# A change to a kernel

A Trainium2 kernel in raw Bass. Each change is traced through the code before it is run; then its result is given, and at the end why.

## The inputs

From the reference program:

~~~python
D_MODEL = 1024
BATCH = 1
SEQ = 512
DEPTH = 1
POOL_WINDOWS = (2, 4, 8, 16)
POOL_GROUPS = len(POOL_WINDOWS)
POOL_GROUP_DIM = D_MODEL // 16
POOL_WIDTH = POOL_GROUPS * POOL_GROUP_DIM
ATTN_PATTERNS = ((128, 1), (512, 4), (2048, 16))
N_ATTN_GROUPS = len(ATTN_PATTERNS)
HEAD_DIM = 64
HEADS_PER_GROUP = 4
N_ATTN_HEADS = N_ATTN_GROUPS * HEADS_PER_GROUP
ATTN_WIDTH = N_ATTN_HEADS * HEAD_DIM
ATTN_OUT_WIDTH = HEADS_PER_GROUP * HEAD_DIM
ROPE_THETA = 10000.0
BLOCK = 128
N_BRANCHES = 2
IN_WIDTH = POOL_WIDTH + 3 * ATTN_WIDTH + N_BRANCHES * D_MODEL
D_FF = ((8 * D_MODEL // 3 + 255) // 256) * 256
N_MOD = 9
EPS = 1e-6
DEPTH_2 = 2
N_MIXERS = 2
N_CONV_LAYERS = (DEPTH_2 + N_MIXERS - 1) // N_MIXERS
N_ATTN_LAYERS = DEPTH_2 // N_MIXERS
CONV_WIDTH = 3
N_HEADS = 16
KV_LATENT = 128
N_IDX_HEADS = 8
IDX_DIM = 64
TOPK_MAX = 256
Q_BLOCK = 128
ATTN_IN_WIDTH = N_HEADS * KV_LATENT + KV_LATENT + N_IDX_HEADS * IDX_DIM + IDX_DIM + N_IDX_HEADS
N_BUCKETS = 32
def setup_inputs(seed=0):
    out = dict(first_inputs(seed))
    for name, value in second_inputs(seed + 1).items():
        if name != "x":
            out[name + "_2"] = value
    return out
def setup_inputs(seed=0):
    import zlib
    import numpy as np
    out = dict(_drawn_inputs(seed))
    spreads = {}
    factors = {'g_norm_ffn1': 4.297,
     'g_norm_mix': 4.205,
     'pool_scale': 2.729,
     'g_norm_ffn2': 4.483,
     'kv_norm_g_2': 8.0,
     'kidx_ln_g_2': 8.0,
     'kidx_ln_b_2': 8.0,
     'router_bg_2': 6.78,
     'router_be_2': 8.0}
    for name, (base, spread) in spreads.items():
        noise = np.random.default_rng([zlib.crc32(name.encode()), seed]).standard_normal(out[name].shape)
        drawn = base * np.exp(spread * noise) if base else spread * noise
        out[name] = __import__('jax').numpy.asarray(drawn.astype(out[name].dtype))
    for name, factor in factors.items():
        out[name] = (out[name] * factor).astype(out[name].dtype)
    return out
~~~

## The kernel

This version passes the check below. Parts that the changes do not touch are left out, as marked.

~~~python
from contextlib import ExitStack
import numpy as np
import concourse.bass as bass
from concourse import mybir
F32 = mybir.dt.float32
I32 = mybir.dt.int32
U32 = mybir.dt.uint32
F32R = mybir.dt.float32r
ALU = mybir.AluOpType
ACT = mybir.ActivationFunctionType
AXX = mybir.AxisListType.X
P = 128
SEQ = 512
D = 1024
KT = D // P
# ... lines 16 to 88 left out
        for half in range(2):
# ... lines 90 to 102 left out
        self.eng, self.sem, self.n = eng, sem, 0
# ... lines 104 to 108 left out
def build(nc, A, out):
    with ExitStack() as ctx:
# ... lines 111 to 113 left out
        def sem(name):
            if name not in _sems:
                _sems[name] = ctx.enter_context(nc.semaphore(name))
            return _sems[name]
        H = sb("H", [P, KT, SEQ])
        HT = H[:].rearrange("p k s -> p (k s)").rearrange("p (t d) -> p t d", t=TT)
        with nc.sbuf_tensor("U", [P, KT, SEQ], F32) as U:
            pass
        SEL = sb("picked", [P, TT, PAIRS], F32R)
# ... lines 123 to 155 left out
        before = keep[:, CC["before"]:CC["before"] + P]
        counting = keep[:, CC["count"]:CC["count"] + 2 * MAX_TURNS]
        lane = keep[:, CC["lane"]:CC["lane"] + P]
        invf = keep[:, CC["invf"]:CC["invf"] + 1]
        fold = keep[:, CC["fold"]:CC["fold"] + 32]
        turn_sign = keep[:, CC["turn"]:CC["turn"] + 1]
        def area(at, *shape):
            n = int(np.prod(shape))
            assert at + n <= 28544, (at, shape)
            v = arena[:, at:at + n]
            if len(shape) == 2:
                v = v.rearrange("p (a b) -> p a b", a=shape[0])
            if len(shape) == 3:
                v = v.rearrange("p (a b c) -> p a b c", a=shape[0], b=shape[1])
            return v
        def rounded(at, a, b):
            assert at + a * b <= 28544
            return parts[:, at:at + a * b].rearrange("p (a b) -> p a b", a=a)
        def col(name, i=0):
            return par[:, PC[name] + i:PC[name] + i + 1]
        spread = nc.dram_tensor("bias_spread", [P, HEADS2, 640], F32, kind="Internal").ap()
        scratch = nc.dram_tensor("bias_rows", [HEADS2, 640], F32, kind="Internal").ap()
        lnrows = nc.dram_tensor("ln_rows", [8, D], F32, kind="Internal").ap()
        xtok = area(0, TT, D)
        G = area(0, FT, SEQ)
        AC = area(11264, 2, 2, 256)
        AROW = area(11264, 2, 512)
        CZ = area(8192, KT, 32)
        UP = (rounded(12288, KT, SEQ), rounded(16384, KT, SEQ))
# ... lines 185 to 190 stand in the diff
        WHM = rounded(14432, 3, CHUNK)
        WHG = rounded(20576, 1, CHUNK)
        WHO = rounded(22624, 1, CHUNK)
        WHQ = rounded(2048, 3, CHUNK)
        Q = area(0, 6, SEQ)
        K = area(3072, 6, SEQ)
        MG = area(0, KT, SEQ)
        V = area(6144, 3, TT, 256)
        S1 = area(9216, 4, 768)
        PT1 = area(12288, 2, 768)
        PB = area(9216, 2, 528)
        PS2 = area(10272, 2, 528)
        PS4 = area(11328, 2, 528)
        PRC = area(12384, 2, SEQ)
        PD = area(13408, 2, SEQ)
        GT = area(14432, 16, SEQ)
        cosT = area(22624, SEQ)
        sinT = area(23136, SEQ)
        band = area(23648, CLASSES, SEQ)
        mod4 = area(25696, P)
        wpool = area(25952, 2, P)
        YA = area(26208, 2, SEQ)
        YP = area(27232, 2, SEQ)
        RT = area(26208, 2, SEQ)
        RT2 = area(9216, SEQ)
        TB = area(26624, 3, SEQ)
        posi = arena[:, 26624:26624 + SEQ].bitcast(I32)
# ... lines 218 to 221 left out
        BC = area(3080, KT, SEQ)
        XTH = rounded(0, TT, D)
        XTL = rounded(12288, KT, SEQ)
        OH = rounded(20480, TT, P)
        OH32 = OH.bitcast(F32)
        EQ = area(20992, 2, TT, P)
        BEFORE = rounded(21504, 1, P)[:, 0]
        ONES = rounded(21632, 1, P)[:, 0]
# ... lines 230 to 232 left out
        EAZ = rounded(23552 + 832, 7, 64)
        EA = EAZ[:, 3:7]
        NUMBER = rounded(21760, 1, EXPERTS)[:, 0]
        YH = rounded(23552, 2, 512)
        YL = rounded(24576, 2, 512)
        XG = area(25600, D)
        OHT = rounded(26624, 1, SEQ)[:, 0]
# ... lines 240 to 354 left out
        for j in range(4):
            for which, at in enumerate((1024, 2048, 0)):
                stream_a.append((tall(A["conv_w_in"], at + 256 * j, 256), KT, 256,
                                 ("conv_c", "conv_h", "conv_b")[which], 2 * j + 2))
        outs(stream_a, "conv_out", A["conv_w_out"], KT)
# ... lines 360 to 386 left out
        for which in "ab":
            for n, slot in enumerate(slots[which]):
# ... lines 389 to 398 left out
        for name, which, ns in [
# ... lines 400 to 407 left out
                ("conv_out", "a", range(first["conv_out"], first["conv_out"] + 4)),
# ... lines 409 to 413 left out
        tiles_at, n_ = {}, 0
        for name, m in (("ffn0", KT), ("ffn0_out", 2 * FT), ("mix", KT), ("mix_out", KT), ("ffn1", KT), ("ffn1_out", 2 * FT),
                        ("conv", KT), ("conv_out", KT), ("dsa_q", TT),
                        ("dsa_out", 2 * HEADS2)):
            tiles_at[name] = n_
# ... lines 419 to 462 left out
        def landed(eng, which, n, more=0):
            eng.wait_ge(sem(f"w_{slots[which][n]}"), 16 * count[which][n] + more)
        ATT = dict(mm=16, s=16, max=16, e=16, ri=16, p=16, tp=8, pt=8, pv=16, y=8)
        OUTS = ("ffn0_out", "mix_out", "ffn1_out", "conv_out", "dsa_out")
        block = ctx.enter_context(nc.Block())
        def first_turn(eng, layer):
            return eng.value_load(plan[0:1, 0:1], min_val=QUADS, max_val=MAX_TURNS) if layer else 0
        def last_turn(eng, layer):
            low = (layer + 1) * QUADS - 1
            return eng.value_load(plan[0:1, 1:2], min_val=low, max_val=(layer + 1) * MAX_TURNS - 1)
        @block.sync
        def _(sp):
            def load(which, n):
                src, nk, cols, _, _ = streams[which][n]
                slot = slots[which][n]
                if isinstance(src, list):
                    for piece, c0, c1 in src:
                        sp.dma_start(wview(slot, nk, cols)[:, :, c0:c1], piece).then_inc(sem(f"w_{slot}"), 16)
                    return
                sp.dma_start(wview(slot, nk, cols), src).then_inc(sem(f"w_{slot}"), 16)
            def rows_of(layer, j, e):
                w = ("exp_w1", "exp_w3", "exp_w2")[j]
                one = A[w][layer, e:e + 1] if isinstance(e, int) else A[w][layer, bass.ds(e, 1)]
                return one.rearrange("a (p k) n -> p (a k) n", p=P)
            def matrix(layer, j, i, e):
                dst = W13[i][:, j].rearrange("p (k n) -> p k n", k=KT) if j < 2 else W2[i]
                sp.dma_start(dst, rows_of(layer, j, e)).then_inc(sem(f"w_e{3 * i + j}"), 16)
            def row_half(layer, i, f, e, ready):
                sp.dma_start(W2[i][:, f], rows_of(layer, 2, e)[:, f]).then_inc(sem(ready), 16)
            def first_rows_whole():
                sp.nop().then_inc(sem("w_first"), 32)
            def ahead(layer, e):
                for j in range(2):
                    sp.dma_start(AHEAD[:, j].rearrange("p (k n) -> p k n", k=KT), rows_of(layer, j, e)).then_inc(sem("w_ahead"), 16)
            for n in range(len(stream_a)):
                if n == 2:
                    sp.dma_start(xtok, A["x"].rearrange("a (t p) d -> p (a t) d", p=P)).then_inc(sem("x_in"), 16)
                if freed["a"][n]:
                    s, v = freed["a"][n]
                    sp.wait_ge(sem(s), v)
                load("a", n)
# ... lines 504 to 512 stand in the diff
                    matrix(layer, slot % 2, slot // 2, slot // 2)
# ... lines 514 to 519 stand in the diff
                first_rows_whole()
                sp.wait_ge(sem("resid_tp"), 4 * layer + 4)
                ahead(layer, QUAD)
                sp.wait_ge(sem("moe_plan"), layer + 1)
                def quad(q, ended):
                    for i in range(1, QUAD):
                        for j in range(2):
                            sp.wait_ge(sem("turn_ab"), ended * 2 + (1 + i // 2))
                            matrix(layer, j, i, q * QUAD + i)
                    sp.wait_ge(sem("turn_y"), ended * 2 + 2)
                    whole = QUAD if not isinstance(q, int) else 2
                    for i in range(whole):
                        matrix(layer, 2, i, q * QUAD + i)
                    if whole == QUAD:
                        first_rows_whole()
                        return
                    for f, ready in enumerate(("w_first", None)):
                        for i in range(2, QUAD):
                            row_half(layer, i, f, q * QUAD + i, ready or f"w_e{3 * i + 2}")
                with sp.Fori(1, QUADS - 1) as q:
                    quad(q, sp.value_load(FREED[0:1, bass.ds(q, 1)], min_val=0, max_val=2 * MAX_TURNS - 2))
                    for j in range(2):
                        sp.wait_ge(sem(f"w_e{j}"), q * 16 + 16 * (1 + QUADS * layer))
                    ahead(layer, q * QUAD + QUAD)
                quad(QUADS - 1, sp.value_load(FREED[0:1, QUADS - 1:QUADS], min_val=0, max_val=2 * MAX_TURNS - 2))
                if layer == 0:
                    last = last_turn(sp, 0)
                    for n in range(len(stream_b)):
                        if n < 4:
                            sp.wait_ge(sem("turn_ab"), last * 2 + 2)
                        else:
                            s, v = freed["b"][n]
                            sp.wait_ge(sem(s), v)
                        load("b", n)
            pieces = [(t, slice(0, D)) for t in range(3)] + [(3, slice(0, 512)), (3, slice(512, D))]
            for i, (t, C) in enumerate(pieces):
                sp.wait_ge(sem("final"), i + 1)
                sp.dma_start(out[0, P * t:P * t + P, C], HT[:, t, C]).then_inc(sem("stored"), 16)
            sp.wait_ge(sem("stored"), 80)
        @block.gpsimd
        def _(pool):
# ... lines 561 to 577 left out
            pool.wait_ge(sem("side_out"), 1)
# ... lines 579 to 617 left out
            for layer in range(2):
                pool.wait_ge(sem("moe_plan"), layer + 1)
                with pool.Fori(1, QUADS) as q:
                    ended = pool.value_load(FREED[0:1, bass.ds(q, 1)], min_val=0, max_val=2 * MAX_TURNS - 2)
                    pool.wait_ge(sem("w_ahead"), q * 32 + 32 * (QUADS - 1) * layer)
# ... lines 623 to 625 left out
                if layer:
# ... lines 627 to 630 left out
                else:
# ... lines 632 to 645 left out
                    for i in range(HEADS2, 4 * HEADS2):
                        qb, h = i // HEADS2, i % HEADS2
                        n = (qb + 1) * P
                        if i >= HEADS2 + 3:
                            pool.wait_ge(sem("att_max"), ATT["max"] + i - 2)
# ... lines 651 to 662 left out
        def _(act):
# ... lines 664 to 667 left out
            def evac(dst, src, s):
                A_(dst, src, ACT.Copy).then_inc(sem(s), 1)
# ... lines 670 to 686 left out
            def tile_high(dst, src):
                A_(dst, src, ACT.Copy).then_inc(sem("t_high"), 1)
            def out_high(name, kts, rhs, dst, ready, norm_no=None, staged=False):
                n = 2 * -(-kts // 4)
                for q in range(n):
                    if name == "mix_out" and q == 1:
                        pass
                    elif q or name == "mix_out":
                        weights_high(split_at[name] + q)
                    if (kts > KT or q < n // 2) and (q or not staged):
                        if kts > KT and q >= 2:
                            act.wait_ge(sem(name + "_used"), q - 1)
                        k0 = 4 * (q % (n // 2))
                        for k in range(k0, min(k0 + 4, kts)):
                            if q < n // 2:
                                ready(k)
                            tile_high(dst[0][:, out_slot(name, q) + k - k0], rhs(k))
                    if name == "mix_out" and q == 1:
                        weights_high(split_at[name] + q)
                    if q == n // 2 + 1 and norm_no is not None:
                        squares(norm_no, range(4))
# ... lines 708 to 711 left out
            def norm(i, shift, split=False):
# ... lines 713 to 730 left out
                for k in range(KT):
# ... lines 732 to 734 left out
                    if split:
                        A_(UP[0][:, k], U[:, k], ACT.Identity, bias=shift(k)).then_inc(sem("t_high"), 1)
                        continue
                    A_(U[:, k], U[:, k], ACT.Identity, bias=shift(k)).then_inc(sem("u"), 1)
                    if k:
                        act.wait_ge(sem("u"), k)
                        tile_high(UM[0][:, k - 1], U[:, k - 1])
                if i == 1:
                    act.wait_ge(sem("u"), KT)
                    tile_high(UM[0][:, KT - 1], U[:, KT - 1])
            def ffn(i):
# ... lines 746 to 763 left out
                act.wait_ge(sem("t_low"), tiles_at[f"ffn{i}"] + KT)
                for k in range(4):
                    act.wait_ge(sem("ffn_g"), base + k + 1)
                    tile_high(STAGE[0][:, k], G[:, k])
# ... lines 768 to 772 left out
                out_high(f"ffn{i}_out", FT, lambda k: G[:, k], UP, ready, 1 + 2 * i, True)
# ... lines 774 to 791 left out
                A_(UQ[0][:, :, P * t:P * t + P], U[:, :, P * t:P * t + P], ACT.Copy).then_inc(sem("t_high"), 1)
# ... lines 793 to 913 left out
            evac(LROW[0:64], bank[7][0:64, 64:64 + P], "side_out")
# ... lines 915 to 921 left out
            def halves_swapped(r, src):
                if r >= 2:
                    act.wait_ge(sem("rope"), r - 1)
                for at in range(0, P, 32):
                    A_(bank[4 + r % 2][at:at + 32, :], src[at ^ 32:(at ^ 32) + 32, :], ACT.Copy)
            for m in range(MIX):
                act.wait_ge(sem("mix_tile"), m + 1)
                src = bank[m % 4][:]
                if 6 <= m < 18:
                    halves_swapped(m - 6, bank[m % 4])
                if m < 4:
                    evac(V[:, 0, m], src[:, 0:256], "mix_evac")
                elif m < 6:
                    evac(PB[:, m - 4, 16:528], src, "mix_evac")
                elif m < 12:
                    act.wait_ge(sem("tables"), 2)
                    evac(Q[:, m - 6], src, "mix_evac")
                elif m < 18:
                    evac(K[:, m - 12], src, "mix_evac")
                else:
                    evac(V[:, 1:3, m - 18], src.rearrange("p (g n) -> p g n", g=2), "mix_evac")
# ... lines 943 to 951 left out
            def exponential(p):
                for s in range(2):
                    u = 2 * p + s
                    act.wait_ge(sem("att_max"), u + 1)
# ... lines 956 to 963 left out
                act.wait_ge(sem("att_tp"), p + 1)
                act.wait_ge(sem("att_pv"), 2 * p)
                for s in range(2):
                    st.did(A_(PT1[:, s, 0:512], bank[4 + s][:], ACT.Copy))
                A_(PT1[:, :, 512:768], bank[6][:].rearrange("p (s n) -> p s n", s=2), ACT.Copy).then_inc(sem("att_pt"), 1)
            exponential(0)
            branch_gate(0)
            scaled(0)
            for p in range(1, 8):
                exponential(p)
                branch_gate(2 * p - 1)
                scaled(p)
                turned(p - 1)
                if p < 7:
                    weights_high(split_at["gates"] + p + 1)
                branch_gate(2 * p)
            turned(7)
            branch_gate(15)
            out_high("mix_out", KT, lambda k: MG[:, k], UP_MIX, lambda k: act.wait_ge(sem("merged"), k + 1), 2)
            weights_high(split_at["ffn1"])
            weights_high(split_at["ffn1"] + 1)
            norm(2, lambda k: mod[:, 48 + k:49 + k], True)
            ffn(1)
            for i in range(2):
                weights_high(split_at["conv"] + i)
            norm(3, lambda k: epsc[:, 2:3], True)
# ... lines 990 to 996 stand in the diff
                evac(HT[:, g // 2, 512 * (g % 2):512 * (g % 2) + 512], bank[6 + g % 2][:], "side_out")
            for d in range(KT):
                act.wait_ge(sem("conv_c"), d + 1)
                if d >= 2:
                    act.wait_ge(sem("conv_u"), d - 1)
# ... lines 1002 to 1012 stand in the diff
            weights_high(split_at["dsa_qi"])
            weights_high(split_at["dsa_qi"] + 1)
            weights_high(split_at["dsa_q"])
            act.wait_ge(sem("var"), 1)
            A_(DS[:, 216:224], DS[:, 192:200], ACT.Sqrt).then_inc(sem("sdev"), 1)
            for t in range(4):
                act.wait_ge(sem("qi_mm"), t + 1)
                evac(QI[:, t], bank[t][:], "qi")
                if t == 1:
                    weights_high(split_at["dsa_q"] + 1)
            def query(h):
                act.wait_ge(sem("dsa_q"), h + 1)
                A_(Q2[:, h], query_bank(h)[:], ACT.Copy, scale=-LATENT ** -0.5).then_inc(sem("q2"), 1)
            query(0)
            query(1)
            act.wait_ge(sem("kv_tp"), 1)
            evac(CKVT, bank[6][:], "kvt")
            act.wait_ge(sem("kv_tp"), 2)
            evac(KIT, bank[7][:], "kvt")
            m = 0
            for qb in range(1, TT):
                for h in range(IDX_HEADS):
                    act.wait_ge(sem("idx_mm"), m + 1)
                    if m >= 2:
                        act.wait_ge(sem("idx_acc"), m - 1)
                    A_(IR[:, m % 2, 0:(qb + 1) * P], bank[m % 4][:, 0:(qb + 1) * P], ACT.Relu,
# ... lines 1039 to 1045 left out
            for i in range(len(units) + 3):
                if i < len(units):
                    n = (units[i][0] + 1) * P
                    act.wait_ge(sem("att_max"), ATT["max"] + i + 1)
                    A_(S2[:, i % 4, 0:n], S2[:, i % 4, 0:n], ACT.Exp, scale=-1.0, bias=DS[:, i:i + 1],
                       accum_out=DS[:, 64 + i:65 + i]).then_inc(sem("att_e"), 1)
                if 0 <= i - 1 < len(units):
                    u = i - 1
                    n = (units[u][0] + 1) * P
                    act.wait_ge(sem("att_ri"), ATT["ri"] + u + 1)
                    A_(S2[:, u % 4, 0:n], S2[:, u % 4, 0:n], ACT.Copy, scale=DS[:, 128 + u:129 + u])\
                        .then_inc(sem("att_p"), 1)
                if i >= 3:
                    u = i - 3
                    n = (units[u][0] + 1) * P
                    if u % 2 == 0:
                        act.wait_ge(sem("att_tp"), ATT["tp"] + u + 1)
                        if u >= 8:
                            act.wait_ge(sem("att_pv"), ATT["pv"] + u // 4 - 1)
# ... lines 1065 to 1068 left out
            act.wait_ge(sem("att_tp"), ATT["tp"] + 64)
            out_high("dsa_out", HEADS2, lambda k: Q2[:, k], UP,
                     lambda k: act.wait_ge(sem("att_y"), ATT["y"] + 13 + k // 4))
# ... lines 1072 to 1074 left out
        def _(dve):
# ... lines 1076 to 1124 left out
            def tile_low(m, pair, at, src):
                dve.wait_ge(sem("t_high"), m + 1)
                TTn(pair[1][:, at], src, pair[0][:, at].bitcast(F32), ALU.subtract).then_inc(sem("t_low"), 1)
            def out_low(name, kts, rhs, pair, first_half, presum=None, idle={}, half_at=None, staged=False):
                n = 2 * -(-kts // 4)
                m = tiles_at[name]
                for q in range(n):
                    if q in idle:
                        idle[q]()
                    if q == (half_at or n // 2 + 1):
                        first_half()
                    if q:
                        weights_low(split_at[name] + q)
                    if name != "mix_out" and (kts > KT or q < n // 2):
                        k0 = 4 * (q % (n // 2))
                        for k in range(k0, min(k0 + 4, kts)):
                            if q or not (staged or name == "dsa_out"):
                                tile_low(m, pair, out_slot(name, q) + k - k0, rhs(k))
                            m += 1
                    if presum is not None and q == min(n // 2 + 2, n - 1):
                        dve.wait_ge(sem("squares"), 8 * presum - 4)
                        st.did(TTn(U[:, 0], U[:, 0], U[:, 1], ALU.add))
                        st.did(TTn(U[:, 2], U[:, 2], U[:, 3], ALU.add))
                        st.wait()
                        TTn(U[:, 0], U[:, 0], U[:, 2], ALU.add).then_inc(sem("presum"), 1)
# ... lines 1150 to 1154 left out
            def norm(i, gain, parts_of=None, shift=None):
                roots(i)
                dve.wait_ge(sem("rstd"), i + 1)
                def rest(k):
                    dve.wait_ge(sem("t_high"), tiles_at[parts_of] + k + 1)
                    high_part = UP[0][:, k].bitcast(F32)
                    if shift is None:
                        i = TTn(UP[1][:, k], U[:, k], high_part, ALU.subtract)
                    else:
                        i = STT(out=UP[1][:, k], in0=U[:, k], scalar=shift(k), in1=high_part,
# ... lines 1165 to 1173 left out
            def ffn(i):
# ... lines 1175 to 1189 left out
                def pair(c, it, s_next):
                    n = 3 if c in (0, 10) else 2
                    for s in range(2):
# ... lines 1193 to 1198 left out
                        if c == 10 and s == 0:
                            for k in range(4):
                                tile_low(tiles_at[f"ffn{i}_out"] + k, STAGE, k, G[:, k])
# ... lines 1202 to 1224 left out
                out_low(f"ffn{i}_out", FT, lambda k: G[:, k], UP,
                        lambda: gated_add(f"ffn{i}_out", 6, 16 * i, 0), 1 + 2 * i,
                        {4: modulation} if i else {2: angles, 4: modulation}, staged=True)
# ... lines 1228 to 1238 left out
            def deep_add(j, t, half, src):
                n = 4 * j + (4 + t if half else t) + 1
                h = HT[:, t, 512 * half:512 * half + 512]
                STT(out=h, in0=h, scalar=ALPHA, in1=src, op0=ALU.mult, op1=ALU.add).then_inc(sem("ht"), 1)
# ... lines 1243 to 1356 left out
            for k in range(KT):
                dve.wait_ge(sem("t_high"), tiles_at["ffn0"] + k + 1)
                STT(out=UP[1][:, k], in0=U[:, k], scalar=mod[:, k:k + 1], in1=UP[0][:, k].bitcast(F32),
# ... lines 1360 to 1365 left out
            for k in range(KT):
# ... lines 1367 to 1370 left out
                tile_low(tiles_at["mix"] + k, UM, k, U[:, k])
# ... lines 1372 to 1389 left out
            def masked(p):
# ... lines 1391 to 1404 left out
                for s in range(2):
# ... lines 1406 to 1408 left out
                    nc.vector.tensor_reduce(small[:, u:u + 1], S1[:, u % 4], AXX, ALU.max, negate=True)\
                        .then_inc(sem("att_max"), 1)
# ... lines 1411 to 1431 left out
            for d in range(KT):
# ... lines 1433 to 1437 left out
                st.wait()
                TTn(MG[:, d], MG[:, d], RT2[:], ALU.add).then_inc(sem("merged"), 1)
                if d == 1:
                    weights_low(split_at["mix_out"])
                if d:
                    tile_low(tiles_at["mix_out"] + d - 1, UP_MIX, d - 1, MG[:, d - 1])
            tile_low(tiles_at["mix_out"] + KT - 1, UP_MIX, KT - 1, MG[:, KT - 1])
            out_low("mix_out", KT, lambda k: MG[:, k], UP_MIX, lambda: gated_add("mix_out", 2, 8, 0), 2)
            weights_low(split_at["ffn1"])
            gated_add("mix_out", 2, 8, 1)
            weights_low(split_at["ffn1"] + 1)
            norm(2, lambda k: gains[:, 16 + k:17 + k], "ffn1", lambda k: mod[:, 48 + k:49 + k])
            ffn(1)
            weights_low(split_at["conv"])
            gated_add("ffn1_out", 6, 16, 1)
            weights_low(split_at["conv"] + 1)
            norm(3, lambda k: col("g_final", k), "conv")
            weights_low(split_at["conv"] + 2)
            st.did(nc.vector.memset(CU[:, :, 0:2], 0.0))
            st.wait()
            for d in range(KT):
                b3 = 3 * (d % 2)
                cu, cv = CU[:, d % 2], CV[:, d % 2]
                dve.wait_ge(sem("conv_cg"), d + 1)
                dve.wait_ge(sem("conv_h"), d + 1)
                TTn(cu[:, 2:SEQ + 2], bank[b3 + 1][:], CG[:, d % 2], ALU.mult).then_inc(sem("conv_u"), 1)
                dve.wait_ge(sem("conv_u"), d + 1)
# ... lines 1465 to 1470 stand in the diff
                dve.wait_ge(sem("conv_b"), d + 1)
                TTn(BC[:, d], bank[b3 + 2][:], cv, ALU.mult).then_inc(sem("conv_bc"), 1)
                if d % 2 and d < 7:
                    weights_low(split_at["conv"] + 3 * (d // 2 + 1) + 2)
            def deep_out(name, n, j, half, tiles=range(TT)):
# ... lines 1476 to 1482 stand in the diff
            def moe(l):
                dve.wait_ge(sem("rows"), 16 * 12)
                T4 = range(TT)
                r = RK
                best, first_of, best1, best2 = r[:, 0:4], r[:, 4:8], r[:, 8:12], r[:, 12:16]
                oh12, back = r[:, 20:52].rearrange("p (t e) -> p t e", t=TT), r[:, 52:60]
                negm, gden, dif, ex = r[:, 64:68], r[:, 68:72], r[:, 72:76], r[:, 76:80]
                w0, w1, d0, d1 = WT[:, 0:4], WT[:, 4:8], PICK[:, 0:4], PICK[:, 4:8]
                cnt, top4, turns, cum, ones16 = r[:, 144:208], r[:, 208:224], r[:, 224:240], r[:, 240:256], r[:, 256:272]
                whole = r[:, 272:288].bitcast(I32)
                at_quad, before_it = r[:, 528:528 + MAX_TURNS], r[:, 624:624 + MAX_TURNS]
                el, oh, tie, oh1, oh2, rest8 = [r[:, at:at + 32].rearrange("p (t e) -> p t e", t=TT)
                                                for at in (336, 368, 400, 432, 464, 496)]
                E0, E1, tmp = [r[:, at:at + 256].rearrange("p (t n) -> p t n", t=TT) for at in (528, 1792, 1536)]
                past = r[:, 1280:1280 + MAX_TURNS * QUADS].rearrange("p (i q) -> p i q", i=MAX_TURNS)
                pairs = lambda v: v.rearrange("p t (g e) -> p t g e", g=GROUPS)
                over_e = lambda v: v.unsqueeze(3).broadcast_to([P, TT, GROUPS, PER_GROUP])
                over_g = lambda v: v.unsqueeze(2).broadcast_to([P, TT, GROUPS, PER_GROUP])
                over_8 = lambda v: v.unsqueeze(2).broadcast_to([P, TT, 8])
                back4 = back.unsqueeze(1).broadcast_to([P, TT, 8])
                def leading(values, top, hot):
                    seq(TTn(tie, values, over_8(top), ALU.is_equal))
                    seq(TTn(tie, tie, back4, ALU.mult))
                    seq(nc.vector.tensor_reduce(first_of, tie, AXX, ALU.max))
                    seq(TTn(hot, back4, over_8(first_of), ALU.is_equal))
                st.did(TSc(back, counting[:, 0:8], -1.0, 8.0, ALU.mult, ALU.add))
# ... lines 1509 to 1658 left out
            def row_rests(t):
                dve.wait_ge(sem("kv_mm"), t + 1)
                dve.wait_ge(sem("t_high"), tiles_at["dsa_q"] + t + 1)
# ... lines 1662 to 1747 left out
            for i in range(len(units) + 8):
                if i < len(units):
# ... lines 1750 to 1752 left out
                    dve.wait_ge(sem("att_mm"), ATT["mm"] + i + 1)
                    if i >= 4:
                        dve.wait_ge(sem("att_tp"), ATT["tp"] + i - 3)
# ... lines 1756 to 1759 left out
                    nc.vector.tensor_tensor_reduce(S, bank[i % 2][:, 0:n], added, 1.0, 3.0e38,
                                                   ALU.add, ALU.min, DS[:, i:i + 1]).then_inc(sem("att_max"), 1)
                if 0 <= i - 1 < len(units):
                    u = i - 1
                    dve.wait_ge(sem("att_e"), ATT["e"] + u + 1)
                    nc.vector.reciprocal(DS[:, 128 + u:129 + u], DS[:, 64 + u:65 + u]).then_inc(sem("att_ri"), 1)
                if i >= 3 and i % 2 == 0 and i - 3 < len(units):
                    u = i - 3
                    n = (units[u][0] + 1) * P
                    dve.wait_ge(sem("att_tp"), ATT["tp"] + u + 1)
                    if u >= 8:
                        dve.wait_ge(sem("att_pv"), ATT["pv"] + u // 4 - 1)
                    nc.vector.tensor_copy(probs(u), bank[3][:, 0:n].rearrange("p (j q) -> p j q", q=P))\
                        .then_inc(sem("turned_odd"), 1)
                for g in given_at(i - 1):
                    qb, h = units[4 * g]
                    dve.wait_ge(sem("att_pv"), ATT["pv"] + g + 1)
                    nc.vector.tensor_copy(Q2[:, h:h + 4, qb * P:qb * P + P],
                                          bank[4 + g % 2][:].rearrange("p (h q) -> p h q", h=4)).then_inc(sem("att_y"), 1)
                    if g == 14:
                        for k in range(4):
                            tile_low(tiles_at["dsa_out"] + k, UP, out_slot("dsa_out", 0) + k, Q2[:, k])
# ... lines 1782 to 1784 left out
            out_low("dsa_out", HEADS2, lambda k: Q2[:, k], UP, lambda: deep_out("dsa_out", 4, 2, 0), half_at=6)
# ... lines 1786 to 1788 left out
        def _(pe):
# ... lines 1790 to 1851 left out
            def passes(o, w, cols, x, first_, last_):
                for n, (a, b) in enumerate(((w[0], x[0]), (w[0], x[1]), (w[1], x[0]))):
# ... lines 1854 to 1856 left out
            def ffn(i):
                a, b, g, base, s0 = sem("ffn_a"), sem("ffn_b"), sem("ffn_g"), FT * i, split_at[f"ffn{i}"]
                def pair(c, r, it):
                    for s in range(2):
# ... lines 1861 to 1864 left out
                        if it is None and r == s == 0:
                            tiles = [(which, k) for which in range(2) for k in range(KT)]
                            for which, k in sorted(tiles, key=lambda v: v[1]) if i else tiles:
                                if i == 0 and k == 0:
                                    pe.wait_ge(sem("w_low"), s0 + which + 1)
                                pe.wait_ge(sem("t_low"), tiles_at[f"ffn{i}"] + k + 1)
                                x = passes(bank[which][:], both(s0 + which), (k, slice(0, P)),
                                           (UP[0][:, k], UP[1][:, k]), k == 0, k == KT - 1)
                                if k == KT - 1:
                                    x.then_inc((a, b)[which], 1)
                        for which, sm in enumerate((a, b)) if it is not None or r + s else ():
# ... lines 1876 to 1878 left out
                            for k in range(KT):
                                x = passes(bank[2 * s + which][:], w, (k, slice(P * s, P * s + P)),
                                           (UP[0][:, k], UP[1][:, k]), k == 0, k == KT - 1)
# ... lines 1882 to 1887 left out
                outproj(f"ffn{i}_out", FT, UP, 1 + 2 * i)
            def outproj(name, kts, x, norm_no=None):
                i, t = split_at[name], tiles_at[name]
                n = -(-kts // 4)
                def product(half, c, k, d):
                    q = half * n + c
                    at = 4 * (q % 2) + k - 4 * c
                    src = STAGE if out_first(name) and q == 0 else x
                    return passes(bank[(4 * half + d) ^ out_first(name)][:], both(i + q),
                                  (k - 4 * c, slice(P * d, P * d + P)), (src[0][:, at], src[1][:, at]), k == 0, k == kts - 1)
# ... lines 1898 to 1902 left out
                            pe.wait_ge(sem("ffn_g"), FT * (1 + (name == "ffn1_out")))
                            ada_fold(a0, a1)
                        if a1 and half == 1 and c == 0:
                            pe.wait_ge(sem("ada_mod"), a1)
                        pe.wait_ge(sem("w_low"), i + half * n + c + 1)
                        if half == 0 or c < n - 1:
                            for k in tiles:
                                pe.wait_ge(sem("t_low"), t + k + (half * kts if kts > KT else 0) + 1)
                                for d in range(4):
                                    last = product(half, c, k, d)
                            last.then_inc(sem(name + "_used"), 1)
                            continue
                        if norm_no is not None:
                            sums(norm_no, 0, True, "presum", 1 + OUTS.index(name))
                        pe.wait_ge(sem("t_low"), t + kts + (kts if kts > KT else 0))
                        for d in range(4):
                            for k in tiles:
                                last = product(half, c, k, d)
                            if d < 3:
                                last.then_inc(sem("out_bank"), 1)
                            else:
                                last.then_inc(sem(name + "_used"), 1)
                            if d == 2 and norm_no is not None:
                                sums(norm_no, 4, False, "squares", 8 * norm_no - 3)
            def token_output(name, kts, x, turn, logits):
                i, tl, n = split_at[name], tiles_at[name], kts // 4
                def product(half, c, k, t):
# ... lines 1930 to 1940 stand in the diff
                    ready(half, c)
                    for k in range(4 * c, 4 * c + 4):
                        for t in range(TT):
                            last = product(half, c, k, t)
                    last.then_inc(sem(name + "_used"), 1)
                for t in range(TT):
                    for c in (n - 2, n - 1):
                        if t == 0:
                            ready(1, c)
                        for k in range(4 * c, 4 * c + 4):
                            last = product(1, c, k, t)
                        if t == TT - 1:
                            last.then_inc(sem(name + "_used"), 1)
                            if c == n - 2:
                                turn(2)
                    if t < TT - 1:
                        last.then_inc(sem("out_bank"), 1)
                        if t:
                            turn(t - 1)
                        if t == 2:
                            logits(0)
                logits(1)
                logits(2)
                turn(3)
                logits(3)
            def turn_tokens(j, t):
                for h in range(2):
# ... lines 1968 to 1974 left out
            def logits_of(l, t):
                for k in range(4):
                    for half, ready in enumerate(("u_low", "u_high")):
# ... lines 1978 to 1993 left out
            for m in range(4, MIX):
                pe.wait_ge(sem("mix_evac"), m - 3)
                if m < 18:
                    c, j = (m - 4) // 2, m % 2
                    pe.wait_ge(sem("w_low"), split_at["mix"] + c + 1)
                    for k in range(KT):
                        if m == 4:
                            pe.wait_ge(sem("t_low"), tiles_at["mix"] + k + 1)
                        x = passes(bank[m % 4][:], both(split_at["mix"] + c), (k, slice(P * j, P * j + P)),
                                   (UM[0][:, k], UM[1][:, k]), k == 0, k == KT - 1)
                else:
# ... lines 2005 to 2007 left out
                    for k in range(KT):
                        w = [v[:, at:at + 2, 256 * k:256 * k + 256] for v, at in ((WHM, 1), (ring_low, lo))]
                        for n, (a, b) in enumerate(((UM[0], w[0]), (UM[0], w[1]), (UM[1], w[0]))):
# ... lines 2011 to 2073 left out
            for d in range(KT):
# ... lines 2075 to 2078 left out
                for b, y in enumerate((YP, YA)):
# ... lines 2080 to 2087 left out
            def residual(g):
                pe.wait_ge(sem("normed"), 32)
                if g >= 2:
                    pe.wait_ge(sem("side_out"), g)
                for k in range(4):
                    x = tp(bank[6 + g % 2][:, P * k:P * k + P], U[:, 4 * (g % 2) + k, P * (g // 2):P * (g // 2) + P], ident)
                x.then_inc(sem("side_tp"), 1)
            for j in range(4):
                for s in range(2):
                    d = 2 * j + s
                    if d >= 2:
                        pe.wait_ge(sem("conv_bc"), d - 1)
                    names = ("conv_c", "conv_h", "conv_b")
                    if d == 0:
                        pe.wait_ge(sem("w_low"), split_at["conv"] + 2)
                        for k in range(KT):
                            pe.wait_ge(sem("t_low"), tiles_at["conv"] + k + 1)
                            for which in range(2):
                                x = passes(bank[which][:], both(split_at["conv"] + which), (k, slice(0, P)),
                                           (UP[0][:, k], UP[1][:, k]), k == 0, k == KT - 1)
                                if k == KT - 1:
                                    x.then_inc(sem(names[which]), 1)
                    for which in range(3) if d else (2,):
                        n = split_at["conv"] + 3 * j + which
                        pe.wait_ge(sem("w_low"), n + 1)
                        w = both(n)
                        for k in range(KT):
                            x = passes(bank[3 * s + which][:], w, (k, slice(P * s, P * s + P)),
# ... lines 2116 to 2123 stand in the diff
                def residual_back(t):
                    for h in range(2):
                        for k in range(4):
                            x = tp(bank[RESID_BANKS[t][h]][:, P * k:P * k + P], U[:, 4 * h + k, P * t:P * t + P], ident)
                    x.then_inc(sem("resid_tp"), 1)
                residual_back(0)
                residual_back(1)
                pe.wait_ge(sem("moe_ge"), 8 * l + 3)
                counts = bank[5][:, 0:320].rearrange("p (t n) -> p t n", n=EXPERTS)
                mm(counts, ONES, NUMBER.unsqueeze(1).broadcast_to([P, 5, EXPERTS]), start=True, stop=False)
                pe.wait_ge(sem("moe_ea"), l + 1)
                mm(counts[:, 0:4], BEFORE, EA, start=False, stop=False)
                for j in range(TT):
                    x = mm(counts[:, 1:5], ONES, EAZ[:, 3 - j:7 - j], start=False, stop=(j == 3))
                x.then_inc(sem("moe_rank"), 1)
                residual_back(2)
                pe.wait_ge(sem("resid"), 8 * l + 1)
                residual_back(3)
                def gather(i, first_=False):
                    if not first_:
                        pe.wait_ge(sem("turn_oh"), i * 4 + 4)
                    if l or not isinstance(i, int) or i:
                        pe.wait_ge(sem("turn_back"), i)
                    for h in range(2):
                        for t in range(TT):
                            if first_ and h == 0:
                                pe.wait_ge(sem("turn_oh"), i * 4 + (t + 1))
# ... lines 2151 to 2213 left out
                def scatter(i, t, h, at):
                    for j, part in enumerate((YH, YL)):
# ... lines 2216 to 2252 left out
                def last_scatter(t, h):
                    for j, part in enumerate((YH, YL)):
# ... lines 2255 to 2298 left out
            for t in range(TT):
                pe.wait_ge(sem("t_high"), tiles_at["dsa_q"] + t + 1)
# ... lines 2301 to 2310 left out
            for t in range(TT):
                pe.wait_ge(sem("t_low"), tiles_at["dsa_q"] + t + 1)
# ... lines 2313 to 2362 left out
            def logits(u):
                qb, h = units[u]
                n = (qb + 1) * P
                if u >= 2:
                    pe.wait_ge(sem("att_max"), ATT["max"] + u - 1)
# ... lines 2368 to 2371 left out
            def turned(u):
                if u % 2:
                    pe.wait_ge(sem("turned_odd"), u // 2 + 1)
                else:
                    pe.wait_ge(sem("att_pt"), ATT["pt"] + u // 2 + 1)
            for i in range(len(units) + 7):
                if i < len(units):
                    logits(i)
                if 0 <= i - 3 < len(units):
                    u = i - 3
                    pe.wait_ge(sem("att_p"), ATT["p"] + u + 1)
# ... lines 2383 to 2388 left out
                if i >= 7 and g < 16 and j <= units[4 * g][0]:
                    qb = units[4 * g][0]
                    if j == 0:
                        turned(4 * g + 2)
                        turned(4 * g + 3)
                        if g >= 2:
                            pe.wait_ge(sem("att_y"), ATT["y"] + g - 1)
# ... lines 2396 to 2398 left out
            pe.wait_ge(sem("att_y"), ATT["y"] + 16)
            token_output("dsa_out", HEADS2, UP, lambda t: turn_tokens(2, t), lambda t: logits_of(1, t))
# ... lines 2401 to 2431 left out
~~~

## The check

Each version is built for the chip and then run in the instruction-level simulator with its race detector on. The run must end, and the outputs must be finite and agree with the reference within bounds. A version can fail by a data race, a semaphore race, a deadlock, NaN or inf, wrong values, a read of memory that it has not written, or a refusal by the build. The simulator fills memory that was never written with NaN and refuses most reads of bytes that still belong to an earlier tile. The race detector takes semaphore waits and drains, with what follows from them, as order. Queue order serves between TensorE's matmuls and transposes, except in the row-tile case below; on another engine it does not order a compute instruction's write after an earlier compute instruction's read, whatever the distance. It also counts as data races, when nothing orders them, two engines on one PSUM bank and 32-partition quadrant, reads included; two matmuls from different row tiles of one tiling mode into one bank and quadrant; and two Pool instructions in which different Q7 cores both read or both write the same 16 partitions, the cores being counted from each operand's start partition. A wait on an engine's compute instruction covers its earlier compute instructions. Most reads of SBUF or PSUM bytes last written under another tensor's name are refused, padding included.

## Change 1, to the kernel above

~~~diff
--- before.py
+++ after.py
@@ -185,6 +185,7 @@
         UP_MIX = (rounded(4096, KT, SEQ), rounded(9728, KT, SEQ))
         WHI = rounded(20480, WBUF, CHUNK)
         STAGE = [SEL[:, h:h + 2].rearrange("p t d -> p (t d)").rearrange("p (k s) -> p k s", k=4) for h in (0, 2)]
+        EARLY = (rounded(8192, 4, SEQ), rounded(10240, 4, SEQ))
         UM = (ring_low[:, 4:6].rearrange("p r c -> p (r c)").rearrange("p (k s) -> p k s", k=KT),
               SEL[:].rearrange("p t d -> p (t d)").rearrange("p (k s) -> p k s", k=KT))
         UQ = (ring_low[:, 0:2].rearrange("p r c -> p (r c)").rearrange("p (k s) -> p k s", k=KT), UM[1])
@@ -504,9 +505,10 @@
             for layer in range(2):
                 used = last_use["ab"[layer]]
                 name = ("conv_out", "dsa_out")[layer]
-                sp.wait_ge(*((sem("ffn1_out_used"), 12), (sem("att_max"), ATT["max"] + 64))[layer])
-                for j in range(2):
-                    matrix(layer, j, 0, 0)
+                if layer:
+                    sp.wait_ge(sem("att_max"), ATT["max"] + 64)
+                    for j in range(2):
+                        matrix(layer, j, 0, 0)
                 for slot in range(2, 6):
                     s, v = used[slot]
                     sp.wait_ge(sem(s), v)
@@ -514,6 +516,10 @@
                 sp.wait_ge(sem("t_low"), tiles_at[name] + (2 * HEADS2 if layer else KT))
                 for j in range(2):
                     matrix(layer, j, 3, 3)
+                if layer == 0:
+                    sp.wait_ge(sem("conv_out_used"), 3)
+                    for j in range(2):
+                        matrix(layer, j, 0, 0)
                 sp.wait_ge(sem(name + "_used"), 8 if layer else 4)
                 for i in range(QUAD):
                     matrix(layer, 2, i, i)
@@ -990,7 +996,7 @@
             weights_high(split_at["conv"] + 2)
             def conv_ready(k):
                 act.wait_ge(sem("conv_bc"), k + 1)
-                if k == 0:
+                if k == 4:
                     act.wait_ge(sem("conv_b"), 8)
             def residual(g):
                 act.wait_ge(sem("side_tp"), g + 2)
@@ -1002,11 +1008,14 @@
                 evac(CG[:, d % 2], bank[3 * (d % 2)][:], "conv_cg")
                 if d:
                     residual(d - 1)
+                if 2 <= d < 6:
+                    act.wait_ge(sem("conv_bc"), d - 1)
+                    tile_high(EARLY[0][:, d - 2], BC[:, d - 2])
                 if d % 2:
                     for i in range(3 if d < 7 else 1):
                         weights_high(split_at["conv"] + 3 * (d // 2 + 1) + i)
             residual(7)
-            out_high("conv_out", KT, lambda k: BC[:, k], UP, lambda k: conv_ready(k))
+            out_high("conv_out", KT, lambda k: BC[:, k], UP, lambda k: conv_ready(k), staged=True)
             layer_norm(0)
             moe(0)
             layer_norm(1)
@@ -1465,6 +1474,8 @@
                 seq(TSc(cv, cu[:, 0:SEQ], col("conv_k", d), None, ALU.mult))
                 seq(STT(out=cv, in0=cu[:, 1:SEQ + 1], scalar=col("conv_k", 8 + d), in1=cv, op0=ALU.mult, op1=ALU.add))
                 seq(STT(out=cv, in0=cu[:, 2:SEQ + 2], scalar=col("conv_k", 16 + d), in1=cv, op0=ALU.mult, op1=ALU.add))
+                if 2 <= d < 6:
+                    tile_low(tiles_at["conv_out"] + d - 2, EARLY, d - 2, BC[:, d - 2])
                 if d % 2:
                     for i in range(2 if d < 7 else 1):
                         weights_low(split_at["conv"] + 3 * (d // 2 + 1) + i)
@@ -1476,7 +1487,7 @@
                 for t in tiles:
                     bank_ready(name, n, half, t)
                     deep_add(j, t, half, bank[4 * half + t][:])
-            out_low("conv_out", KT, lambda k: BC[:, k], UP, lambda: None)
+            out_low("conv_out", KT, lambda k: BC[:, k], UP, lambda: None, staged=True)
             dve.wait_ge(sem("side_out"), 9)
             deep_out("conv_out", 2, 0, 0)
             layer_norm(0, lambda t: deep_out("conv_out", 2, 0, 1, (t,)))
@@ -1930,11 +1941,15 @@
                     q = half * n + c
                     at = out_slot(name, q) + k - 4 * c
                     w = both(i + q)
-                    for m, (a, b) in enumerate(((x[0], w[0]), (x[0], w[1]), (x[1], w[0]))):
+                    src = EARLY if name == "conv_out" and c == 0 else x
+                    for m, (a, b) in enumerate(((src[0], w[0]), (src[0], w[1]), (src[1], w[0]))):
                         last = mm(bank[4 * half + t][:], a[:, at, P * t:P * t + P], b[:, k - 4 * c, :],
                                   start=(k == m == 0), stop=(k == kts - 1 and m == 2))
                     return last
                 def ready(half, c):
+                    if name == "conv_out" and (half, c) == (1, 0):
+                        pe.wait_ge(sem("conv_bc"), 8)
+                        pe.wait_ge(sem("side_out"), 9)
                     pe.wait_ge(sem("w_low"), i + half * n + c + 1)
                     pe.wait_ge(sem("t_low"), tl + 4 * c + 4 + (kts if half and kts > KT else 0))
                 for half, c in [(0, c) for c in range(n)] + [(1, c) for c in range(n - 2)]:
@@ -2116,8 +2131,8 @@
                                        (UP[0][:, k], UP[1][:, k]), k == 0, k == KT - 1)
                         x.then_inc(sem(names[which]), 1)
                     residual(d)
-            pe.wait_ge(sem("conv_bc"), 8)
-            pe.wait_ge(sem("side_out"), 9)
+            pe.wait_ge(sem("conv_bc"), 7)
+            pe.wait_ge(sem("conv_cg"), 8)
             pe.wait_ge(sem("rows"), 16 * 12)
             token_output("conv_out", KT, UP, lambda t: turn_tokens(0, t), lambda t: logits_of(0, t))
             def moe(l):
~~~

### Trace

Step 1, the diff in order.
- Hunk 1 adds `EARLY`, two views of `parts`: floats 8192 to 10239 and 10240 to 12287.
- Hunk 2 (SP) drops the layer-0 wait `ffn1_out_used` 12 together with the first load of expert 0.
- Hunk 3 puts that load after a wait on `conv_out_used` 3.
- Hunk 4 moves the `conv_b` 8 wait from k = 0 to k = 4.
- Hunk 5 adds four `tile_high` into `EARLY[0]` in ACT's conv loop, d = 2..5, and sets `staged=True`.
- Hunk 6 adds four `tile_low` into `EARLY[1]` in DVE's conv loop, d = 2..5.
- Hunk 7 sets `staged=True` in `out_low`.
- Hunk 8 (PE) reads `EARLY` for c == 0 and waits for `conv_bc` 8 and `side_out` 9 before (1, 0).
- Hunk 9 reduces PE's entry waits to `conv_bc` 7 and `conv_cg` 8.

Step 2, the bytes of `EARLY`. `BC = area(3080, KT, SEQ)` ends at 3080 + 4096 = 7176, and `UP` starts at 12288, so `EARLY` lies between them. FT is 2816 / 128 = 22, so `G` covers 0 to 11263; `AC` and `AROW` cover 11264 to 12287. These are the visible earlier users, besides `CZ` and the attention areas. Are they finished? ACT's first write to `EARLY` comes at d = 2, after `act.wait_ge(sem("conv_c"), d + 1)`, that is conv_c 3. PE increments it after all of ffn1_out. The G reads by ACT and DVE feed t_high and t_low, which PE waited on in ffn1_out. The old DMA relied on `ffn1_out_used` 12, an earlier PE instruction than conv_c 3, so the new wait covers at least as much. The placements of `CU`, `CV`, `CG` and `W13` are left out. Three double buffers of about 512 columns fit in the 3080 floats below `BC`. One expert's two matrices take 2 × 8 × 256 = 4096 floats, the size of `EARLY`, if the expert width is 256, as two 128-row halves in `W2[i][:, f]` suggest.

Step 3, counters. Can early tiles disturb t_high or t_low? `norm(3, ..., True)` makes ACT's eight conv tiles first. The early tiles then number `tiles_at["conv_out"]` + 0..3, and out_high at q = 0 is skipped by `(q or not staged)`; q = 1 makes 4..7. In out_low, q = 0 skips tile_low but still runs `m += 1`, so q = 1 waits for tiles 4..7. Totals stay at KT, each counter still rises on one engine in order, and no number is repeated.

Step 4, does the conv loop deadlock? Take d = 2. ACT waits conv_c 3, conv_u 1, evacuates CG, runs residual(1) on side_tp 3, then waits conv_bc 1. PE finished residual(1) before iteration 2, whose own entry wait is conv_bc d - 1 = 1, so both are already given. DVE at d = 2 has conv_cg 3, computes cv, and waits for the first early t_high, which ACT gives without anything from DVE past d = 0.
At d = 3 DVE blocks in tile_low before `weights_low(split_at["conv"] + 6)`. The t_high needs conv_c 4 (chunks conv+3, made at d = 1), side_tp 4 and conv_bc 2. PE's residual(2) needs side_out 2, from ACT's residual(0) at d = 1. No cycle.
At d = 5, k = 3: conv_c 6 uses chunk conv+6, made at d = 3; conv_bc 4 comes from DVE's d = 3. At d = 6 and 7 the added branches are off.

Step 5, data hazards in those tiles. DVE reads `BC[:, d-2]`, which it wrote itself. Queue order would not suffice, and the Trainium skill's VectorE page warns that the `DRAIN` after every DVE op does not make a same-engine read-after-write safe. Here a semaphore path exists: conv_bc d-1 to ACT, then t_high to DVE. `EARLY[0]` as read by DVE is ordered by the same t_high. Each EARLY slot is written once, as F32R through `parts`, the way UP is, so names and operand types agree.

Step 6, UP. May ACT overwrite UP[0] while conv matmuls read it? Its first UP tile is now k = 4, where `act.wait_ge(sem("conv_b"), 8)` stands, and conv_b 8 is the last conv product. DVE's UP[1] writes wait on that t_high. The k = 0..3 tiles no longer touch UP. Closed.

Step 7, PSUM at PE's earlier entry. Half 0 writes `bank[t]`, banks 0 to 3. For d = 6, bank 0 is read by ACT (conv_cg 7) and banks 1 and 2 by DVE (conv_u 7, conv_bc 7). For d = 7, bank 3 is read by ACT (conv_cg 8), bank 4 by DVE, bank 5 by DVE. The entry waits conv_bc 7 and conv_cg 8 cover banks 0 to 3 exactly. Half 1 writes banks 4 to 7; with n = 8 // 4 = 2, the list `range(n - 2)` is empty, so its first product follows `ready(1, 0)` at t = 0, with conv_bc 8 (banks 4, 5) and side_out 9 (banks 6, 7). The PSUM page's bank-and-quadrant collision rule is met.

Step 8, which slots does PE read? For c = 0, q is 0 then 2, and `at = out_slot(name, q) + k`. `out_slot` is left out. Tiles are stored only at q = 0 and 1 for KT tiles, so q = 2 must name q = 0's slot; outproj's analogous form is 4 * (q % 2), giving 0..3. An offset of 4 would leave EARLY's four slots, but nothing printed suggests it. `ready` waits t_low tl + 4 before c = 0, covering all four EARLY pairs; c = 1 waits tl + 8.

Step 9, SP. conv_out_used increments: (0,0) gives 1, (0,1) gives 2, and at t = 3 c = 0 gives 3, c = 1 gives 4. Count 3 follows the last product that reads EARLY, k = 3, t = 3, since matmuls complete in order. The expert-0 DMA is therefore after every EARLY read, and ACT's and DVE's accesses precede it through t_low. Expert 3's load still waits for all KT t_low, which frees BC; its address is unprinted, but being freed with BC suggests the lower region. The ring loads keep their `used[slot]` waits, which follow conv. Nothing in conv_out waits for SP's expert loads, so the later load causes no cycle.

Step 10, weights. ACT calls `weights_high(conv_out + 1)` before tiles 4..7. Besides the chunk's own load, it can wait only on conv products already issued or on earlier buffers. The wait that needs half 0's progress belongs to later chunks, after tiles 4..7 are made. DVE follows the same order.

Step 11, weighing. No fault was found. The riskiest access is PE's half-0 write to bank 3 before conv_bc 8, closed by `pe.wait_ge(sem("conv_cg"), 8)`; next is the reuse of EARLY by expert 0, closed by `sp.wait_ge(sem("conv_out_used"), 3)`. What remains open is hidden placement in 8192 to 12287 and `out_slot`. The forecast is a pass; a data race on an unprinted area would be the likeliest failure.

Verdict before the run: it passes the check (chance of passing: 84 in 100).

### Result

The version passed the check. It also gave the right result on a Trainium2 chip.

## Why change 1 passed

A near version failed with a data race:

~~~text
RaceCondition: Single-core race (core 0)
READ(U) without proper synchronization with prior op WRITE(picked) which is Activation instruction #477, but this READ is only synchronized with Activation instructions through #474.
Prior Instruction I-1940 : ACT Activation wait:S[conv_bc]>=1 out=[dt.float32r@picked_set:[[4096, 128], [1, 512]]] in=[dt.float32@arena_set+3080:[[28544, 128], [1, 512]], 0, 1, 0] func=ActivationFunctionType.Copy  update:S[t_high]++1
[cut]
~~~

From that version to this one (the hunks that bear on the fault; 3 others are left out):

~~~diff
--- before.py
+++ after.py
@@ -186,4 +186,5 @@
         WHI = rounded(20480, WBUF, CHUNK)
         STAGE = [SEL[:, h:h + 2].rearrange("p t d -> p (t d)").rearrange("p (k s) -> p k s", k=4) for h in (0, 2)]
+        EARLY = (rounded(8192, 4, SEQ), rounded(10240, 4, SEQ))
         UM = (ring_low[:, 4:6].rearrange("p r c -> p (r c)").rearrange("p (k s) -> p k s", k=KT),
               SEL[:].rearrange("p t d -> p (t d)").rearrange("p (k s) -> p k s", k=KT))
@@ -515,4 +517,8 @@
                 for j in range(2):
                     matrix(layer, j, 3, 3)
+                if layer == 0:
+                    sp.wait_ge(sem("conv_out_used"), 3)
+                    for j in range(2):
+                        matrix(layer, j, 0, 0)
                 sp.wait_ge(sem(name + "_used"), 8 if layer else 4)
                 for i in range(QUAD):
@@ -1005,5 +1011,5 @@
                 if 2 <= d < 6:
                     act.wait_ge(sem("conv_bc"), d - 1)
-                    tile_high(STAGE[0][:, d - 2], BC[:, d - 2])
+                    tile_high(EARLY[0][:, d - 2], BC[:, d - 2])
                 if d % 2:
                     for i in range(3 if d < 7 else 1):
~~~

The easiest break is where the four early tiles are put while the conv loop still runs. U is released at once (`with nc.sbuf_tensor("U", ...) as U: pass`) and `SEL = sb("picked", ...)` follows; the message, which sets a write of picked against a read of U, shows that they share bytes. `STAGE` is a view of `SEL`.

The near version wrote `STAGE[0][:, d - 2]`. Its instruction I-1940 waits `S[conv_bc]>=1` and writes 512 floats at the start of picked, so it is the tile of d = 2. At that time PE still has residual tiles to transpose out of U: `residual(g)` reads `U[:, 4 * (g % 2) + k, ...]`, and even g reads k = 0 to 3. The reader is cut off; likely it is `residual(2)`, whose only printed wait on ACT is `side_out` 2, from before that tile.

The deciding rule behind the message is that a read needs a semaphore path from another engine's earlier write to those bytes. Here a wait after the write would not do, since the tile replaces the values of U that the read wants; the read has to come first, or the tile has to go elsewhere. `EARLY = (rounded(8192, 4, SEQ), rounded(10240, 4, SEQ))` moves the tiles to floats 8192 to 12287, between BC's end at 7176 and UP at 12288. For layer 0, expert 0's first two matrices then wait for `conv_out_used` 3, after the last matmul that reads `EARLY`.

The trace in hindsight. Steps 2 and 9 decided it: the place of `EARLY` and its release at `conv_out_used` 3. The trace did not mention that picked and U share bytes, the trap the near version met.

Step 4 is false at "without anything from DVE past d = 0": conv_c 3 uses chunk conv+3, whose low part DVE makes at d = 1. That is before DVE's wait at d = 2, so no cycle follows.

Step 2's list of "visible earlier users" omits UP_MIX[1], floats 9728 to 13823, and the pool buffers from 9216; both are used before ffn1.

Step 2 guessed the places of CU, CV and CG and the expert width; step 8 guessed `out_slot`, step 9 expert 3's address. The pass settles that these do no harm in the simulator; the chip run gave right values.

To carry over. When tiles are staged earlier than before, list every tensor that shares the staging bytes, including one allocated over a released name, and check that its last reader is ordered before the first early write.
